# A change to a kernel

A Trainium2 kernel in raw Bass for eight cores. Each change is traced through the code before it is run; then its result is given, and at the end why.

## The reference

~~~python
import jax, jax.numpy as jnp
from jax import lax
import numpy as np
D_MODEL = 1024
BATCH = 1
SEQ = 16384
DEPTH = 1
DEC_BATCH = 8
DEC_SEQ = 32
PAST_LEN = 4096
CHUNK = 64
MIX_WIDTH = D_MODEL
CONV_WIDTH = MIX_WIDTH // 2
CONV_HEADS = 8
CONV_K = 3
CONV_HIST = CONV_K - 1
POOL_WIDTH = MIX_WIDTH - CONV_WIDTH
POOL_WINDOWS = (2, 4, 8, 16)
POOL_GROUPS = len(POOL_WINDOWS)
POOL_GROUP = POOL_WIDTH // POOL_GROUPS
POOL_HIST = max(POOL_WINDOWS) - 1
IN_COLS = 3 * CONV_WIDTH + POOL_WIDTH
D_FF = 4 * D_MODEL
PLE_DIM = 256
EPS = 1e-6
kernel_name = "hybrid_conv_pool_streaming_encoder_step"
def _rms(x, g):
    x32 = x.astype(jnp.float32)
    y = x32 * lax.rsqrt(jnp.mean(x32 * x32, axis=-1, keepdims=True) + EPS) * g.astype(jnp.float32)
    return y.astype(x.dtype)
def _conv_mix(bg, cg, v, hist, w_conv):
    L = v.shape[1]
    h = cg * v
    hp = jnp.concatenate([hist.astype(h.dtype), h], axis=1)
    conv = w_conv[0] * hp[:, :L] + w_conv[1] * hp[:, 1:L + 1] + w_conv[2] * hp[:, 2:]
    return bg * conv, hp[:, -CONV_HIST:]
def _pool_mix(u, hist, start, w_pool, pool_scale):
    Bn, L, _ = u.shape
    up = jnp.concatenate([hist.astype(u.dtype), u], axis=1)
    c = jnp.cumsum(up.astype(jnp.float32), axis=1)
    c = jnp.pad(c, ((0, 0), (1, 0), (0, 0)))
    pos = start + jnp.arange(L)
    means = []
    for g, w in enumerate(POOL_WINDOWS):
        sl = slice(g * POOL_GROUP, (g + 1) * POOL_GROUP)
        s = c[:, POOL_HIST + 1:, sl] - c[:, POOL_HIST + 1 - w:POOL_HIST + 1 - w + L, sl]
        cnt = jnp.minimum(pos + 1, w).astype(jnp.float32)
        means.append(s / cnt[None, :, None])
    mean = jnp.concatenate(means, axis=-1)
    d = (mean - u.astype(jnp.float32)).astype(u.dtype).reshape(Bn, L, POOL_GROUPS, POOL_GROUP)
    y = jnp.einsum('blgc,gcd->blgd', d, w_pool).reshape(Bn, L, POOL_WIDTH) * pool_scale
    return y, up[:, -POOL_HIST:]
def _layer(x, p, conv_hist, pool_hist, start, g_mix, w_in, w_conv, w_pool, pool_scale, w_out,
           g_mlp, w_up, w_down, g_ple, w_ple, w_ple_gate):
    h = _rms(x, g_mix)
    z = h @ w_in
    bg = z[..., :CONV_WIDTH]
    cg = z[..., CONV_WIDTH:2 * CONV_WIDTH]
    v = z[..., 2 * CONV_WIDTH:3 * CONV_WIDTH]
    u = z[..., 3 * CONV_WIDTH:]
    a, new_conv = _conv_mix(bg, cg, v, conv_hist, w_conv)
    b, new_pool = _pool_mix(u, pool_hist, start, w_pool, pool_scale)
    x = x + jnp.concatenate([a, b], axis=-1) @ w_out
    f = jax.nn.relu(_rms(x, g_mlp) @ w_up)
    x = x + (f * f) @ w_down
    x = x + (p @ w_ple) * jax.nn.sigmoid(_rms(x, g_ple) @ w_ple_gate)
    return x, new_conv, new_pool
def setup_inputs(seed: int = 0) -> dict:
    key = jax.random.key(seed)
    ks = jax.random.split(key, 24)
    f32 = jnp.float32
    nrm = lambda k, s, sc: jax.random.normal(k, s, f32) * sc
    gain = lambda k, s: 1.0 + 0.05 * jax.random.normal(k, s, f32)
    return {
        "x_prompt": nrm(ks[0], (BATCH, SEQ, D_MODEL), 1.0),
        "x_sample": nrm(ks[1], (DEC_BATCH, DEC_SEQ, D_MODEL), 1.0),
        "state_conv": nrm(ks[2], (DEPTH, DEC_BATCH, CONV_HIST, CONV_WIDTH), 1.0),
        "state_pool": nrm(ks[3], (DEPTH, DEC_BATCH, POOL_HIST, POOL_WIDTH), 1.0),
        "p_prompt": nrm(ks[4], (DEPTH, BATCH, SEQ, PLE_DIM), 1.0),
        "p_sample": nrm(ks[5], (DEPTH, DEC_BATCH, DEC_SEQ, PLE_DIM), 1.0),
        "g_mix": gain(ks[6], (DEPTH, D_MODEL)),
        "w_in": nrm(ks[7], (DEPTH, D_MODEL, IN_COLS), D_MODEL ** -0.5),
        "w_conv": nrm(ks[8], (DEPTH, CONV_K, CONV_WIDTH), CONV_K ** -0.5),
        "w_pool": nrm(ks[9], (DEPTH, POOL_GROUPS, POOL_GROUP, POOL_GROUP), POOL_GROUP ** -0.5),
        "pool_scale": gain(ks[10], (DEPTH, POOL_WIDTH)),
        "w_out": nrm(ks[11], (DEPTH, MIX_WIDTH, D_MODEL), MIX_WIDTH ** -0.5),
        "g_mlp": gain(ks[12], (DEPTH, D_MODEL)),
        "w_up": nrm(ks[13], (DEPTH, D_MODEL, D_FF), D_MODEL ** -0.5),
        "w_down": nrm(ks[14], (DEPTH, D_FF, D_MODEL), D_FF ** -0.5),
        "g_ple": gain(ks[15], (DEPTH, D_MODEL)),
        "w_ple": nrm(ks[16], (DEPTH, PLE_DIM, D_MODEL), PLE_DIM ** -0.5),
        "w_ple_gate": nrm(ks[17], (DEPTH, D_MODEL, D_MODEL), D_MODEL ** -0.5),
        "g_final": gain(ks[18], (D_MODEL,)),
    }
def reference(x_prompt, x_sample, state_conv, state_pool, p_prompt, p_sample, g_mix, w_in, w_conv,
              w_pool, pool_scale, w_out, g_mlp, w_up, w_down, g_ple, w_ple, w_ple_gate, g_final):
    xp = x_prompt
    xs = x_sample
    conv_p_list, pool_p_list, conv_s_list, pool_s_list = [], [], [], []
    zero_conv = jnp.zeros((x_prompt.shape[0], CONV_HIST, CONV_WIDTH), x_prompt.dtype)
    zero_pool = jnp.zeros((x_prompt.shape[0], POOL_HIST, POOL_WIDTH), x_prompt.dtype)
    for i in range(DEPTH):
        params = (g_mix[i], w_in[i], w_conv[i], w_pool[i], pool_scale[i], w_out[i],
                  g_mlp[i], w_up[i], w_down[i], g_ple[i], w_ple[i], w_ple_gate[i])
        xp, cp, pp = _layer(xp, p_prompt[i], zero_conv, zero_pool, 0, *params)
        xs, cs, ps = _layer(xs, p_sample[i], state_conv[i], state_pool[i], PAST_LEN, *params)
        conv_p_list.append(cp)
        pool_p_list.append(pp)
        conv_s_list.append(cs)
        pool_s_list.append(ps)
    y_prompt = _rms(xp, g_final)
    y_sample = _rms(xs, g_final)
    new_conv_prompt = jnp.stack(conv_p_list)
    new_pool_prompt = jnp.stack(pool_p_list)
    new_conv_sample = jnp.stack(conv_s_list)
    new_pool_sample = jnp.stack(pool_s_list)
    return (y_prompt, y_sample, new_conv_prompt, new_pool_prompt, new_conv_sample, new_pool_sample)
~~~

## The kernel

This version passes the check below. Parts that the changes do not touch are left out, as marked.

~~~python
import numpy as np
import concourse.bass as bass
import concourse.mybir as mybir
from concourse.bass_utils import run_bass_kernel_spmd
F32 = mybir.dt.float32
BF16 = mybir.dt.bfloat16
AF = mybir.ActivationFunctionType
ALU = mybir.AluOpType
NCORES = 8
D = 1024
KD = 8
NPT = 2048
NSAMP = 32
# ... lines 14 to 22 stand in the diff
EPS = 1e-6
WINDOWS = (2, 4, 8, 16)
ARENA_BYTES = 212736
ZORDER = [("u", 0), ("u", 1), ("u", 2), ("u", 3), ("v", 0), ("v", 1), ("c", 0), ("c", 1), ("b", 0), ("b", 1),
          ("v", 2), ("v", 3), ("c", 2), ("c", 3), ("b", 2), ("b", 3)]
# ... lines 28 to 31 left out
class Node:
    __slots__ = ("i", "engs", "fns", "cost", "preds", "succs", "dma", "flight", "sem", "late", "eng", "val", "table",
                 "store", "left", "ready")
class Prog:
    ENGS = ("pe", "act", "dve", "pool", "sp")
# ... lines 37 to 45 left out
    def _new_sem(self, name):
        cm = self.nc.semaphore(name)
# ... lines 48 to 53 left out
    def place(self, key, off, nbytes):
        lo, hi = off, off + nbytes
        mine = []
        for k, (a, b) in self.where.items():
            if a < hi and lo < b:
                mine.append(k)
                self.near[k].append(key)
        assert key not in self.where, key
        self.where[key] = (lo, hi)
        self.near[key] = mine
    def _note(self, engs, fns, cost, reads, writes):
        n = Node()
        n.i, n.engs, n.fns, n.cost = len(self.nodes), engs, fns, cost
        n.preds, n.succs, n.dma, n.flight, n.sem, n.table, n.store = set(), [], False, 0.0, None, None, False
# ... lines 68 to 83 left out
    def op(self, engs, fns, cost, reads=(), writes=(), table=None):
        if not isinstance(engs, tuple):
            engs = (engs,)
        if not isinstance(fns, (list, tuple)):
            fns = [fns]
        n = self._note(engs, list(fns), cost if isinstance(cost, tuple) else (cost,) * len(engs), reads, writes)
        n.table = table
        return n
    def dma(self, queue, fn, kb, reads=(), writes=(), store=False, after=()):
        n = self._note((queue,), [fn], (0.7,), reads, writes)
        n.preds.update(after)
        n.dma, n.flight, n.store = True, kb / 330.0, store
        n.sem = self._new_sem("d%d" % n.i)
        return n
# ... lines 98 to 103 left out
        at, t = {}, 10.0
# ... lines 105 to 109 left out
        for _ in range(5):
# ... lines 111 to 114 left out
    def _wires(self):
# ... lines 116 to 120 left out
        while queue:
# ... lines 122 to 125 left out
            for q in active:
                left[q] -= dt / len(active)
                if left[q] < 1e-6:
                    _, n = queue[q].pop(0)
# ... lines 130 to 134 left out
    def _pass(self, at, t):
# ... lines 136 to 149 left out
        place = {q: 0 for q in fixed}
# ... lines 151 to 158 left out
        order = {e: [] for e in self.ENGS}
        self.est = {}
        done = 0
        while done < len(nodes):
            best = None
            for e in self.ENGS:
                cand = None
                for n in pend[e]:
# ... lines 167 to 173 left out
                    key = (start, n.late + (1.5 if n.table not in (None, table) else 0.0), n.i)
# ... lines 175 to 178 left out
            key, n, e = best
# ... lines 180 to 207 left out
        self.order = order
    def emit(self, block):
# ... lines 210 to 217 left out
        def run(e):
            def body(h):
                seen = {}
                for n in self.order[e]:
# ... lines 222 to 235 left out
                    last.then_inc(n.sem, 16 if n.dma else 1)
# ... lines 237 to 243 left out
        block.scalar(run("act"))
        block.vector(run("dve"))
        block.tensor(run("pe"))
class Bump:
    def __init__(self, base, limit):
# ... lines 249 to 255 stand in the diff
        return o
def c_act(n):
    return 0.12 + 0.00094 * n
def c_dve(n):
    return 0.15 + 0.00105 * n
def c_acts(n):
    return 0.20 + 0.00097 * n
def c_dves(n):
    return 0.20 + 0.0014 * n
def c_dve2(n):
    return 0.15 + 0.0014 * n
def c_pool(n):
    return 0.12 + 0.0022 * n
def c_pools(n):
    return 0.10 + 0.00105 * n
def c_pe(n):
    return 0.0025 + n / 2400.0
def build_program(debug=False):
    nc = bass.Bass("TRN2", target_bir_lowering=False)
    def din(name, shape):
# ... lines 276 to 289 stand in the diff
    ps_cms = [nc.psum_tensor("ps%d" % i, [128, 512], F32) for i in range(8)]
    PS = [cm.__enter__() for cm in ps_cms]
    pg = Prog(nc)
    def vf32(off, n):
        return arena[:, off // 4: off // 4 + n]
    def vbf(off, n):
        return arena[:, off // 4: off // 4 + n // 2].bitcast(BF16)
    ACCB = 6
    bankrot, kept = [0], {ACCB, ACCB + 1}
    def nextbank():
        while bankrot[0] % 8 in kept:
            bankrot[0] += 1
        b = bankrot[0] % 8
# ... lines 303 to 309 stand in the diff
        X.append(vf32(o, KD * W[t]).rearrange("p (k n) -> p k n", k=KD))
# ... lines 311 to 318 stand in the diff
    sthist = cst[:, 80:148].rearrange("p (c n) -> p c n", c=4)
# ... lines 320 to 337 stand in the diff
        pg.place(("wout", h), wout_o + h * 8192, 8192)
    win_o = per.take(32768)
    win = vbf(win_o, 16384).rearrange("p (h k n) -> p h k n", h=8, k=KD)
    for h in range(8):
        pg.place(("win", h), win_o + h * 4096, 4096)
    R0 = per.p
    r = Bump(R0, ARENA_BYTES)
# ... lines 345 to 354 stand in the diff
    def make_ctx(tag, n):
        c = Ctx()
        c.tag = tag
        c.n = n
        c.off = {}
        def piece(name, k, size, dt=4):
            o = c.off[name] = r.take(k * size * dt)
            for i in range(k):
# ... lines 363 to 379 stand in the diff
    for i in range(2):
        pg.place(("up", i), up_o[i], 8192)
        pg.place(("dn", i), up_o[i] + 8192, 8192)
    wgate = vbf(wout_o, 8192).rearrange("p (k n) -> p k n", k=KD); pg.place(("wgate",), wout_o, 16384)
# ... lines 384 to 418 stand in the diff
            for k in range(KD):
                pg.op("act", lambda e, k=k: e.activation(out=HBUF[i][:, k, 0:n], in_=xs(t, k, self.full), func=AF.Copy,
                                                         scale=gcol[:, g, k:k + 1]),
# ... lines 422 to 428 stand in the diff
        def first(self):
# ... lines 430 to 447 stand in the diff
            self.src, self.sk = self.rt, self.rk
            adders = "pool" if self.full else ("pool", "dve")
# ... lines 450 to 456 stand in the diff
                for m in (2 * n, n):
# ... lines 458 to 464 stand in the diff
            t, n, b = self.t, self.n, nextbank()
            rt, rk = self.rt, self.rk = self.slot()
            ri = rk[1]
            for k in range(KD):
                self.square(k, ("act", "dve", "pool"))
# ... lines 470 to 472 left out
            ks = (0,) + tuple(range(top + 1, KD))
            for i, k in enumerate(ks):
                self.onesum(b, k, i == 0, i == len(ks) - 1)
            pg.op("act", lambda e: e.activation(out=rt[:, 0:1], in_=epsb[:, 0:1], func=AF.Exp), 0.2,
                  reads=[("tmp", i) for i in range(NTMP)], writes=[rk], table="exp")
            self.root(b)
# ... lines 479 to 485 stand in the diff
            def square(e):
                if e is nc.scalar:
                    return e.activation(out=self.at(k), in_=xs(t, k), func=AF.Square)
                return e.tensor_tensor(out=self.at(k), in0=xs(t, k), in1=xs(t, k), op=ALU.mult)
            pg.op(engs, square, tuple(cost[e] for e in engs), reads=[("x", t, k)], writes=[("sqk", k)])
# ... lines 491 to 493 left out
        def root(self, b):
            n, rt, rk = self.n, self.rt, self.rk
# ... lines 496 to 498 left out
        def S(self):
            n, b = self.n, nextbank()
            pg.op("pe", lambda e: e.matmul(PS[b][:, 0:n], lhsT=ones, rhs=self.src, start=True, stop=True), 4 * c_pe(n),
                  reads=[("ones",), self.sk], writes=[("ps", b)])
            self.end(b)
        def end(self, b):
            n, rt, rk = self.n, self.rt, self.rk
# ... lines 506 to 509 left out
        def finish(self, b, pooled):
            t, g, n = self.t, self.g, self.n
            rt, rk = self.slot()
# ... lines 513 to 522 left out
            for k in range(KD):
                if k in pooled:
                    pg.op("pool", lambda e, k=k: e.tensor_tensor(out=xs(t, k), in0=xs(t, k), in1=rt, op=ALU.mult),
                          c_pool(n), reads=[("x", t, k), rk], writes=[("x", t, k)])
                else:
                    pg.op("dve", lambda e, k=k: e.scalar_tensor_tensor(out=xs(t, k), in0=xs(t, k), scalar=gcol[:, g, k:k + 1],
                                                                       in1=PS[b][:, 0:n], op0=ALU.mult, op1=ALU.mult),
                          c_dve(n), reads=[("x", t, k), ("ps", b), ("cst",)], writes=[("x", t, k)])
# ... lines 531 to 537 stand in the diff
            for k in range(KD):
                if k in shared:
                    pg.op("act", lambda e, k=k: e.activation(out=xs(t, k), in_=xs(t, k), func=AF.Copy, scale=gcol[:, g, k:k + 1]),
                          c_acts(n), reads=[("x", t, k), ("cst",)], writes=[("x", t, k)])
                    pg.op("pool", lambda e, k=k: e.tensor_tensor(out=xs(t, k), in0=xs(t, k), in1=self.rt, op=ALU.mult),
                          c_pool(n), reads=[("x", t, k), self.rk], writes=[("x", t, k)])
                else:
                    pg.op("dve", lambda e, k=k: e.scalar_tensor_tensor(out=xs(t, k), in0=xs(t, k), scalar=gcol[:, g, k:k + 1],
                                                                       in1=self.rt, op0=ALU.mult, op1=ALU.mult),
                          c_dve2(n), reads=[("x", t, k), self.rk, ("cst",)], writes=[("x", t, k)])
# ... lines 548 to 560 stand in the diff
        fns = [lambda e, k=k: e.matmul(PS[b][:, 0:zn], lhsT=win[:, ch, k, half * 128:half * 128 + 128], rhs=HBUF[hi][:, k, 0:zn],
                                       start=(k == 0), stop=(k == 7)) for k in range(KD)]
        if split:
            for k in range(KD):
                pg.op("pe", fns[k], c_pe(zn), reads=[("win", ch), ("H", hi, k)], writes=[("ps", b)])
        else:
            pg.op("pe", fns, KD * c_pe(zn), reads=[("win", ch)] + [("H", hi, k) for k in range(KD)], writes=[("ps", b)])
        return b
    def zev(t, kind, c, b):
        for seg in segs(t):
# ... lines 571 to 577 stand in the diff
        mo = 0 if C is CP else LASTP
        z0 = p0 + hist
        if kind == "u":
            lead = 15 if hist else 0
            pg.op("dve", lambda e: e.tensor_tensor(out=C.U[:, c, 15 - lead:15 + n], in0=PS[b][:, z0 - lead:z0 + n],
                                                   in1=N.rt[:, z0 - lead:z0 + n], op=ALU.mult),
                  c_dve(n), reads=[("ps", b), N.rk], writes=[("U", T, c)])
            src, skey, L = C.U[:, c, :], ("U", T, c), n + 15
            for lev in range(c + 1):
                sh = 1 << lev
                lo = 15 if lev == c else (1 << (lev + 1)) - 1
# ... lines 589 to 592 left out
                src, skey = dst, ("S", T, lev % 2)
# ... lines 594 to 597 left out
            if hist:
                tmp = C.S[:, oth, 15:31]
# ... lines 600 to 623 left out
        else:
            pg.op("dve", lambda e: e.tensor_tensor(
                out=MIX[t % 2][:, c, mo:mo + n], in0=PS[b][:, z0:z0 + n], in1=C.acc[:, slot, 0:n], op=ALU.mult), c_dve(n),
                reads=[("ps", b), ("acc", T, slot)], writes=[("mix", t % 2, c)])
    def pmgroup(t, c):
        b = nextbank()
# ... lines 630 to 647 stand in the diff
        T = C.tag
        pg.op("dve", lambda e: e.tensor_copy(out=C.so[:, :, 0:2], in_=C.hcv[:, :, n:n + 2]), 0.1,
              reads=[("hcv", T, c) for c in range(4)], writes=[("so", T)])
        pg.op("dve", lambda e: e.tensor_copy(out=C.so[:, :, 2:17], in_=C.U[:, :, n:n + 15]), 0.15,
              reads=[("U", T, c) for c in range(4)] + [("so", T)], writes=[("so", T)])
        pg.dma("sp", lambda e: e.dma_start(out=dst.rearrange("p (c n) -> p c n", c=4), in_=C.so), 34, reads=[("so", T)], store=True)
    def load_up(j):
        pg.dma("pool", lambda e: e.dma_start(out=UPB[j % 2], in_=w_up[j % NB].rearrange("p (k n) -> p k n", k=KD)), 2048, writes=[("up", j % 2)])
    def load_dn(j):
        pg.dma("pool", lambda e: e.dma_start(out=DNB[j % 2], in_=w_down[j % NB].rearrange("p (k n) -> p k n", k=4)), 2048, writes=[("dn", j % 2)])
    rrot = [0]
# ... lines 659 to 689 stand in the diff
        return cple(t, d), cgate(t, d)
# ... lines 691 to 708 stand in the diff
    N3 = [Norm(t, 2) for t in range(NT)]
    NL = [Norm(t, 3) for t in range(NT)]
    def loadwin(h, after=()):
        return pg.dma("pool", lambda e: e.dma_start(out=win[:, h, :, :], in_=w_in[h].rearrange("p (k n) -> p k n", k=KD)), 1024,
# ... lines 713 to 723 stand in the diff
    pg.op("act", lambda e: e.activation(out=RT[3][:, 0:1], in_=epsb[:, 0:1], func=AF.Exp), 0.2, reads=[("epsb",)],
          writes=[("rt", 3)], table="exp")
    wq = [loadwin(h, [xq[0]] if h == 0 else ()) for h in range(8)]
    pg.dma("pool", lambda e: e.dma_start(out=wpl, in_=w_pool.rearrange("p (g n) -> p g n", g=4)), 128, writes=[("wpl",)])
    wo = [pg.dma("pool", lambda e, h=h: e.dma_start(out=wout[:, h, :, :], in_=w_out[h].rearrange("p (k n) -> p k n", k=KD)), 2048,
                 writes=[("wout", h)]) for h in range(2)]
# ... lines 730 to 749 left out
    def zrun(t, lo, hi):
        for i in range(lo, hi):
# ... lines 752 to 754 left out
            if 0 < t < NT - 1:
                if i == (6 if t == 1 else 3):
                    N1[t + 1].xg()
                    N1[t + 1].pre()
                if i == (13 if t == 1 else 10):
# ... lines 760 to 781 stand in the diff
    idle(2, 8)
    held = zhold(0, 0, 1)
    N1[0].quarter(sb, 2)
    N1[0].quarter(sb, 3)
# ... lines 786 to 801 left out
    L = NT - 1
# ... lines 803 to 808 left out
    def up(j, t):
        w = fw[0]
        fw[0] += 1
        for c in range(4):
            ugroup(j, t, w, c)
        return (j, w)
    def down(jw, t, mid=()):
        mid = dict(mid)
        for d in range(KD):
            dgroup(jw, t, d)
            for st in mid.get(d, ()):
                st()
    def gate(t, d):
# ... lines 822 to 848 stand in the diff
    def after(r):
        j = 0 if r < 0 else runs[r][0]
        for k, _ in runs[r + 1:]:
            if k % 2 == j % 2:
# ... lines 853 to 867 left out
    at(i + 2, 0, NL[3].pre)
    at(i + 2, 7, NL[3].S)
    for i, (r, j, t) in enumerate(steps):
        a = up(j, t)
# ... lines 872 to 879 stand in the diff
        if 0 <= q:
            if ph == 0:
                if 0 < g < 4:
                    NL[g - 1].y(range(KD))
                    if g + 1 < NT:
# ... lines 885 to 914 left out
    N, sb = NL[4], None
# ... lines 916 to 950 left out
def _rows(w, k):
    return np.ascontiguousarray(w.reshape(k, 128, -1).transpose(1, 0, 2).reshape(128, -1))
def kernel(x_prompt, x_sample, state_conv, state_pool, p_prompt, p_sample, g_mix, w_in, w_conv,
# ... lines 954 to 959 left out
    shared = {
# ... lines 961 to 964 left out
        "w_ple": _rows(f(w_ple)[0], 2), "w_gate": _rows(f(w_ple_gate)[0], 8),
        "w_pool": np.ascontiguousarray(f(w_pool)[0].transpose(1, 0, 2).reshape(128, 512)),
    }
    in_maps = []
    for c in range(NCORES):
# ... lines 970 to 985 stand in the diff
        return np.ascontiguousarray(a.reshape(128, 4, 17).transpose(2, 1, 0).reshape(17, 512))
    last = state(rs[NCORES - 1]["st_p"])
    each = np.stack([state(rs[c]["st_s"]) for c in range(NCORES)], axis=0)
    return (y_prompt.astype(np.float32), y_sample.astype(np.float32), last[None, None, 0:2], last[None, None, 2:17],
            each[None, :, 0:2], each[None, :, 2:17])
~~~

## The check

Each version is built for the chip and then run in the instruction-level simulator with its race detector on. The run must end, and the outputs must be finite and agree with the reference within bounds. A version can fail by a data race, a semaphore race, a deadlock, NaN or inf, wrong values, a read of memory that it has not written, or a refusal by the build. The simulator fills memory that was never written with NaN and refuses most reads of bytes that still belong to an earlier tile.

## Change 1, to the kernel above

~~~diff
--- before.py
+++ after.py
@@ -14,9 +14,12 @@
 NTOK = NPT + NSAMP
 NHALO = 16
 NT = 5
-TN = NTOK // NT
-TW0 = TN + NHALO
-LASTP = TN - NSAMP
+TS = (456, 432, 432, 432, 328)
+OFF = tuple(sum(TS[:t]) for t in range(NT + 1))
+assert OFF[NT] == NTOK
+TW0 = TS[0] + NHALO
+TM = max(TS)
+LASTP = TS[-1] - NSAMP
 DFF = 4096
 NB = 8
 FB = DFF // NB
@@ -249,7 +252,7 @@
         self.p = base
         self.limit = limit
     def take(self, nbytes):
-        nbytes = (nbytes + 63) // 64 * 64
+        nbytes = (nbytes + 31) // 32 * 32
         o = self.p
         self.p += nbytes
         assert self.p <= self.limit, ("SBUF arena overflow", self.p, self.limit)
@@ -276,14 +279,14 @@
         return nc.dram_tensor(name, list(shape), F32, kind="ExternalInput").ap()
     def dout(name, shape):
         return nc.dram_tensor(name, list(shape), F32, kind="ExternalOutput").ap()
-    xt0 = din("xt0", (128, KD * TW0)); xt = din("xt", (NT - 1, 128, KD * TN))
-    ppt = din("ppt", (NT, 128, 2 * TN))
+    xt = [din("xt%d" % t, (128, KD * (TS[t] if t else TW0))) for t in range(NT)]
+    ppt = [din("ppt%d" % t, (128, 2 * TS[t])) for t in range(NT)]
     cstd = din("cst", (128, NCST))
     w_in = din("w_in", (8, 128, 2048)); w_out = din("w_out", (2, 128, 4096))
     w_up = din("w_up", (NB, 128, 4096)); w_down = din("w_down", (NB, 128, 4096))
     w_ple = din("w_ple", (128, 2048)); w_gate = din("w_gate", (128, 8192))
     w_pool = din("w_pool", (128, 512))
-    yt = dout("yt", (NT, 128, KD * TN))
+    yt = [dout("yt%d" % t, (128, KD * TS[t])) for t in range(NT)]
     st_p = dout("st_p", (128, 68)); st_s = dout("st_s", (128, 68))
     arena_cm = nc.sbuf_tensor("arena", [128, ARENA_BYTES // 4], F32)
     arena = arena_cm.__enter__()
@@ -303,7 +306,7 @@
         bankrot[0] += 1
         return b
     per = Bump(0, ARENA_BYTES)
-    W = [TW0] + [TN] * (NT - 1)
+    W = [TW0] + list(TS[1:])
     X = []
     for t in range(NT):
         o = per.take(KD * W[t] * 4)
@@ -311,8 +314,8 @@
         for k in range(KD):
             pg.place(("x", t, k), o + k * W[t] * 4, W[t] * 4)
     HBUF, H_o = [], []
-    for i in range(3):
-        H_o.append(per.take(KD * TW0 * 2))
+    for i in range(2):
+        H_o.append(per.take(KD * W[i] * 2))
     o = per.take(NCST * 4); cst = vf32(o, NCST); pg.place(("cst",), o, NCST * 4)
     ccol = cst[:, 0:16]
     invc = cst[:, 16:80].rearrange("p (g n) -> p g n", g=4)
@@ -320,18 +323,20 @@
     gcol = cst[:, 148:180].rearrange("p (g k) -> p g k", g=4)
     o = per.take(512); ones = vf32(o, 128); pg.place(("ones",), o, 512)
     o = per.take(64); epsb = vf32(o, 16); pg.place(("epsb",), o, 64)
-    o = per.take(KD * TW0 * 4); SQA = vf32(o, KD * TW0)
-    SQ = SQA.rearrange("p (k n) -> p k n", k=KD)
+    o = per.take(KD * TM * 4); SQA = vf32(o, KD * TM)
+    SQ = SQA[:, 0:7 * TW0].rearrange("p (k n) -> p k n", k=7)
     for q in range(4):
-        pg.place(("sq", 0, q), o + q * 2 * TW0 * 4, 2 * TW0 * 4)
+        pg.place(("sq", 0, q), o + q * 2 * TM * 4, 2 * TM * 4)
     for k in range(KD):
-        pg.place(("sqk", k), o + k * TW0 * 4, TW0 * 4)
+        pg.place(("sqk", k), o + k * TM * 4, TM * 4)
+    for k in range(7):
+        pg.place(("sqf", k), o + k * TW0 * 4, TW0 * 4)
     RT = []
     for i in range(4):
         o = per.take(TW0 * 4); RT.append(vf32(o, TW0)); pg.place(("rt", i), o, TW0 * 4)
     RM = []
-    for t in range(NT):
-        o = per.take(TN * 4); RM.append(vf32(o, TN)); pg.place(("rm", t), o, TN * 4)
+    for t in range(3):
+        o = per.take(TS[t] * 4); RM.append(vf32(o, TS[t])); pg.place(("rm", t), o, TS[t] * 4)
     wout_o = per.take(16384)
     wout = vbf(wout_o, 8192).rearrange("p (h k n) -> p h k n", h=2, k=KD)
     for h in range(2):
@@ -345,10 +350,10 @@
     MIX = []
     mix_o = r.p
     for w in range(2):
-        o = r.take(KD * TN * 2)
-        MIX.append(vbf(o, KD * TN).rearrange("p (k n) -> p k n", k=KD))
+        o = r.take(KD * TS[w] * 2)
+        MIX.append(vbf(o, KD * TS[w]).rearrange("p (k n) -> p k n", k=KD))
         for k in range(KD):
-            pg.place(("mix", w, k), o + k * TN * 2, TN * 2)
+            pg.place(("mix", w, k), o + k * TS[w] * 2, TS[w] * 2)
     o = r.take(1024); wpl = vbf(o, 512).rearrange("p (g n) -> p g n", g=4); pg.place(("wpl",), o, 1024)
     class Ctx:
         pass
@@ -363,17 +368,21 @@
                 pg.place((name, tag, i), o + i * size * dt, size * dt)
             v = vf32(o, k * size) if dt == 4 else vbf(o, k * size)
             return v.rearrange("p (k n) -> p k n", k=k)
+        c.S = piece("S", 2, n + 15)
+        c.vS = piece("vS", 2, n + 2)
         c.U = piece("U", 4, n + 15)
         c.hcv = piece("hcv", 4, n + 2)
-        c.vS = piece("vS", 2, n + 2)
         c.acc = piece("acc", 2, n)
-        c.S = piece("S", 2, n + 15)
         c.dT = piece("dT", 4, n, 2)
         c.so = vf32(so_o, 68).rearrange("p (c n) -> p c n", c=4); pg.place(("so", tag), so_o, 272)
         return c
-    so_o = r.take(68 * 4)
-    CP = make_ctx("p", TN)
+    CP_o = r.p
+    so_o = ARENA_BYTES - 320
+    CP = make_ctx("p", TM)
     CS = make_ctx("s", NSAMP)
+    HA = (0, 1, 0, 1, 0)
+    HB = (2, 1, 0, 3, 4)
+    HTILE = (2, 1, 0, 3, 4)
     up_o = [win_o, win_o + 16384]
     UPB = [vbf(q, 4096).rearrange("p (k n) -> p k n", k=KD) for q in up_o]
     DNB = [vbf(q + 8192, 4096).rearrange("p (k n) -> p k n", k=4) for q in up_o]
@@ -384,35 +393,37 @@
     FT, TMP = [], []
     NFT, NTMP = 4, 6
     for w in range(NFT):
-        o = mix_o + ((w + 2) % 4) * 4 * TN * 2
-        FT.append(vbf(o, 4 * TN).rearrange("p (k n) -> p k n", k=4))
+        o = mix_o + ((w + 2) % 4) * 4 * TM * 2
+        FT.append(vbf(o, 4 * TM).rearrange("p (k n) -> p k n", k=4))
         for k in range(4):
-            pg.place(("fT", w, k), o + k * TN * 2, TN * 2)
-    H_o.append(CP.off["U"])
-    H_o.append(CP.off["U"] + KD * TN * 2)
+            pg.place(("fT", w, k), o + k * TM * 2, TM * 2)
+    assert mix_o + 16 * TM * 2 <= CP_o
+    q = Bump(CP_o, ARENA_BYTES)
+    H_o.append(q.take(KD * TS[HTILE[2]] * 2))
+    for s in range(NTMP):
+        o = q.take(TM * 4); TMP.append(vf32(o, TM)); pg.place(("tmp", s), o, TM * 4)
+    for i in range(3, 5):
+        H_o.append(q.take(KD * TS[HTILE[i]] * 2))
     for i in range(5):
-        w = TW0 if i < 3 else TN
+        w = W[i] if i < 2 else TS[HTILE[i]]
         HBUF.append(vbf(H_o[i], KD * w).rearrange("p (k n) -> p k n", k=KD))
         for k in range(KD):
             pg.place(("H", i, k), H_o[i] + k * w * 2, w * 2)
-    q = Bump(H_o[4] + KD * TN * 2, ARENA_BYTES)
-    for s in range(NTMP):
-        o = q.take(TN * 4); TMP.append(vf32(o, TN)); pg.place(("tmp", s), o, TN * 4)
     o = q.take(4096); wple = vbf(o, 2048).rearrange("p (k n) -> p k n", k=2); pg.place(("wple",), o, 4096)
     PT = []
     for s in range(2):
-        o = q.take(2 * TN * 2); PT.append(vbf(o, 2 * TN).rearrange("p (k n) -> p k n", k=2)); pg.place(("pT", s), o, 2 * TN * 2)
-    HA = (0, 1, 0, 1, 0)
-    HB = (2, 1, 0, 3, 4)
+        w = TS[s]
+        o = q.take(2 * w * 2); PT.append(vbf(o, 2 * w).rearrange("p (k n) -> p k n", k=2)); pg.place(("pT", s), o, 2 * w * 2)
     def xs(t, k, full=False):
         return X[t][:, k, :] if full or t else X[0][:, k, NHALO:TW0]
     def hs(t, k):
-        return HBUF[HB[t]][:, k, 0:TN]
+        return HBUF[HB[t]][:, k, 0:TS[t]]
     rtrot = [0]
+    FQ = ((0, 1), (2, 3), (4, 5), (6, 1))
     class Norm:
         def __init__(self, t, stage):
             self.t, self.g, self.full = t, stage, stage == 0
-            self.n = W[t] if self.full else TN
+            self.n = W[t] if self.full else TS[t]
         def xg(self):
             t, g, n = self.t, self.g, self.n
             i = (HA if self.full else HB)[t]
@@ -422,7 +433,7 @@
                       c_acts(n), reads=[("x", t, k), ("cst",)], writes=[("H", i, k)])
         def slot(self):
             if self.g == 1:
-                return RM[self.t], ("rm", self.t)
+                return RM[self.t % 3][:, 0:self.n], ("rm", self.t % 3)
             i = rtrot[0] % 4
             rtrot[0] += 1
             return RT[i][:, 0:self.n], ("rt", i)
@@ -430,18 +441,20 @@
             n = self.n
             self.rt, self.rk = self.slot()
             for q in range(4):
-                key, k = ("sq", 0, q), 2 * q
-                def square(e, k=k):
+                k, (a, b) = 2 * q, FQ[q]
+                out = SQ[:, min(a, b):max(a, b) + 1:abs(a - b), 0:n]
+                def square(e, k=k, out=out):
                     if e is nc.vector:
-                        return e.tensor_tensor(out=SQ[:, k:k + 2, 0:n], in0=X[0][:, k:k + 2, :], in1=X[0][:, k:k + 2, :], op=ALU.mult)
-                    return e.activation(out=SQ[:, k:k + 2, 0:n], in_=X[0][:, k:k + 2, :], func=AF.Square)
-                pg.op(("act", "dve"), square, (c_act(2 * n), c_dves(2 * n)), reads=[("x", 0, k), ("x", 0, k + 1)], writes=[key])
-                pg.op("dve", lambda e, k=k: e.tensor_tensor(out=SQ[:, k, 0:n], in0=SQ[:, k, 0:n], in1=SQ[:, k + 1, 0:n], op=ALU.add),
-                      c_dves(n), reads=[key], writes=[key])
+                        return e.tensor_tensor(out=out, in0=X[0][:, k:k + 2, :], in1=X[0][:, k:k + 2, :], op=ALU.mult)
+                    return e.activation(out=out, in_=X[0][:, k:k + 2, :], func=AF.Square)
+                pg.op(("act", "dve"), square, (c_act(2 * n), c_dves(2 * n)), reads=[("x", 0, k), ("x", 0, k + 1)],
+                      writes=[("sqf", a), ("sqf", b)])
+                pg.op("dve", lambda e, a=a, b=b: e.tensor_tensor(out=SQ[:, a, 0:n], in0=SQ[:, a, 0:n], in1=SQ[:, b, 0:n], op=ALU.add),
+                      c_dves(n), reads=[("sqf", a), ("sqf", b)], writes=[("sqf", a)])
         def quarter(self, b, q):
-            n = self.n
-            pg.op("pe", lambda e: e.matmul(PS[b][:, 0:n], lhsT=ones, rhs=SQ[:, 2 * q, 0:n], start=(q == 0), stop=(q == 3)), 4 * c_pe(n),
-                  reads=[("ones",), ("sq", 0, q)], writes=[("ps", b)])
+            n, a = self.n, FQ[q][0]
+            pg.op("pe", lambda e: e.matmul(PS[b][:, 0:n], lhsT=ones, rhs=SQ[:, a, 0:n], start=(q == 0), stop=(q == 3)), 4 * c_pe(n),
+                  reads=[("ones",), ("sqf", a)], writes=[("ps", b)])
         def pre(self):
             t, n = self.t, self.n
             self.rt, self.rk = self.slot()
@@ -450,7 +463,7 @@
             cost = lambda m: c_pool(m) if self.full else (c_pool(m), c_dves(m))
             xv = X[t] if self.full or t else X[0][:, :, NHALO:TW0]
             for h in range(2):
-                base, keys = 4 * h * TW0, [("sq", 0, 2 * h), ("sq", 0, 2 * h + 1)]
+                base, keys = 4 * h * TM, [("sq", 0, 2 * h), ("sq", 0, 2 * h + 1)]
                 pg.op("act", lambda e, h=h, base=base: e.activation(out=SQA[:, base:base + 4 * n].rearrange("p (k n) -> p k n", k=4),
                                                                     in_=xv[:, 4 * h:4 * h + 4, :], func=AF.Square),
                       c_act(4 * n), reads=[("x", t, 4 * h + i) for i in range(4)], writes=keys)
@@ -458,7 +471,7 @@
                     pg.op(adders, lambda e, m=m, base=base: e.tensor_tensor(out=SQA[:, base:base + m], in0=SQA[:, base:base + m],
                                                                             in1=SQA[:, base + m:base + 2 * m], op=ALU.add),
                           cost(m), reads=keys, writes=keys)
-            pg.op(adders, lambda e: e.tensor_tensor(out=self.rt, in0=SQA[:, 0:n], in1=SQA[:, 4 * TW0:4 * TW0 + n], op=ALU.add),
+            pg.op(adders, lambda e: e.tensor_tensor(out=self.rt, in0=SQA[:, 0:n], in1=SQA[:, 4 * TM:4 * TM + n], op=ALU.add),
                   cost(n), reads=[("sq", 0, q) for q in range(4)], writes=[self.rk])
         def late(self):
             top = 5
@@ -479,7 +492,7 @@
             pg.op("act", lambda e: e.activation(out=RT[(ri + 1) % 4][:, 0:1], in_=epsb[:, 0:1], func=AF.Sigmoid), 0.2,
                   reads=[rk], writes=[("rt", (ri + 1) % 4)], table="sigmoid")
         def at(self, k):
-            return SQA[:, k * TW0:k * TW0 + self.n]
+            return SQA[:, k * TM:k * TM + self.n]
         def square(self, k, engs):
             t, n = self.t, self.n
             cost = {"act": c_act(n), "dve": c_dves(n), "pool": c_pool(n)}
@@ -531,7 +544,7 @@
             for ks in ((0, 1), (2, 3), (4, 5), (6,), (7,)):
                 lo, hi = ks[0], ks[-1] + 1
                 pg.dma("sp", lambda e, lo=lo, hi=hi: e.dma_start(
-                    out=yt[t][:, lo * TN:hi * TN].rearrange("p (k n) -> p k n", k=hi - lo), in_=X[t][:, lo:hi, :]), (hi - lo) * TN / 2.0,
+                    out=yt[t][:, lo * n:hi * n].rearrange("p (k n) -> p k n", k=hi - lo), in_=X[t][:, lo:hi, :]), (hi - lo) * n / 2.0,
                     reads=[("x", t, k) for k in ks], store=True)
         def y(self, shared=()):
             t, g, n = self.t, self.g, self.n
@@ -548,13 +561,13 @@
                 if k % 2 == 1:
                     src = X[t][:, k - 1:k + 1, NHALO:TW0] if t == 0 else X[t][:, k - 1:k + 1, :]
                     pg.dma("sp", lambda e, k=k, src=src: e.dma_start(
-                        out=yt[t][:, (k - 1) * TN:(k + 1) * TN].rearrange("p (k n) -> p k n", k=2), in_=src), 2 * TN / 2.0,
+                        out=yt[t][:, (k - 1) * n:(k + 1) * n].rearrange("p (k n) -> p k n", k=2), in_=src), n,
                         reads=[("x", t, k - 1), ("x", t, k)], store=True)
     def segs(t):
         if t == 0:
-            return [(CP, 0, TN, NHALO)]
+            return [(CP, 0, TS[0], NHALO)]
         if t < NT - 1:
-            return [(CP, 0, TN, 0)]
+            return [(CP, 0, TS[t], 0)]
         return [(CP, 0, LASTP, 0), (CS, LASTP, NSAMP, 0)]
     def zmm(t, kind, c, split=False):
         b, (ch, half), zn, hi = nextbank(), CHUNK_OF[(kind, c)], W[t], HA[t]
@@ -571,7 +584,7 @@
             zevac(t, kind, c, b, c % 2, N1[t], *seg)
         if t < NT - 1 and kind in ("u", "c"):
             name, buf, n = ("U", CP.U, 15) if kind == "u" else ("hcv", CP.hcv, 2)
-            pg.op("act", lambda e: e.copy(out=buf[:, c, 0:n], in_=buf[:, c, TN:TN + n]), 0.22,
+            pg.op("act", lambda e: e.copy(out=buf[:, c, 0:n], in_=buf[:, c, TS[t]:TS[t] + n]), 0.22,
                   reads=[(name, "p", c)], writes=[(name, "p", c)])
     def zevac(t, kind, c, b, slot, N, C, p0, n, hist):
         T = C.tag
@@ -630,18 +643,18 @@
         ss = segs(t)
         pg.op("pe", [lambda e, C=C, n=n, mo=(0 if C is CP else LASTP): e.matmul(PS[b][:, mo:mo + n], lhsT=wpl[:, c, :], rhs=C.dT[:, c, 0:n],
                                                                                start=True, stop=True) for C, _, n, _ in ss],
-              c_pe(TN), reads=[("wpl",)] + [("dT", C.tag, c) for C, _, _, _ in ss], writes=[("ps", b)])
-        pg.op("act", lambda e: e.activation(out=MIX[t % 2][:, 4 + c, :], in_=PS[b][:, 0:TN], func=AF.Copy, scale=ccol[:, 12 + c:13 + c]),
-              c_act(TN), reads=[("ps", b), ("cst",)], writes=[("mix", t % 2, 4 + c)])
+              c_pe(TS[t]), reads=[("wpl",)] + [("dT", C.tag, c) for C, _, _, _ in ss], writes=[("ps", b)])
+        pg.op("act", lambda e: e.activation(out=MIX[t % 2][:, 4 + c, 0:TS[t]], in_=PS[b][:, 0:TS[t]], func=AF.Copy, scale=ccol[:, 12 + c:13 + c]),
+              c_act(TS[t]), reads=[("ps", b), ("cst",)], writes=[("mix", t % 2, 4 + c)])
     def addback(t, d, b):
-        pg.op("dve", lambda e: e.tensor_tensor(out=xs(t, d), in0=xs(t, d), in1=PS[b][:, 0:TN], op=ALU.add), c_dve(TN),
+        pg.op("dve", lambda e: e.tensor_tensor(out=xs(t, d), in0=xs(t, d), in1=PS[b][:, 0:TS[t]], op=ALU.add), c_dve(TS[t]),
               reads=[("ps", b), ("x", t, d)], writes=[("x", t, d)])
     def ogroup(t, d):
         b = nextbank()
         order = (4, 5, 6, 7, 0, 1, 2, 3)
-        pg.op("pe", [lambda e, k=k, ki=ki: e.matmul(PS[b][:, 0:TN], lhsT=wout[:, d // 4, k, (d % 4) * 128:(d % 4) * 128 + 128],
-                                                    rhs=MIX[t % 2][:, k, :], start=(ki == 0), stop=(ki == 7))
-                     for ki, k in enumerate(order)], KD * c_pe(TN),
+        pg.op("pe", [lambda e, k=k, ki=ki: e.matmul(PS[b][:, 0:TS[t]], lhsT=wout[:, d // 4, k, (d % 4) * 128:(d % 4) * 128 + 128],
+                                                    rhs=MIX[t % 2][:, k, 0:TS[t]], start=(ki == 0), stop=(ki == 7))
+                     for ki, k in enumerate(order)], KD * c_pe(TS[t]),
               reads=[("mix", t % 2, k) for k in range(KD)] + [("wout", d // 4)], writes=[("ps", b)])
         addback(t, d, b)
     def state_out(C, n, dst):
@@ -659,31 +672,31 @@
     def ugroup(j, t, w, c):
         b, rs, hi = nextbank(), rrot[0] % NTMP, HB[t]
         rrot[0] += 1
-        pg.op("pe", [lambda e, k=k: e.matmul(PS[b][:, 0:TN], lhsT=UPB[j % 2][:, k, c * 128:(c + 1) * 128], rhs=hs(t, k),
-                                             start=(k == 0), stop=(k == 7)) for k in range(KD)], KD * c_pe(TN),
+        pg.op("pe", [lambda e, k=k: e.matmul(PS[b][:, 0:TS[t]], lhsT=UPB[j % 2][:, k, c * 128:(c + 1) * 128], rhs=hs(t, k),
+                                             start=(k == 0), stop=(k == 7)) for k in range(KD)], KD * c_pe(TS[t]),
               reads=[("up", j % 2)] + [("H", hi, k) for k in range(KD)], writes=[("ps", b)])
-        pg.op("dve", lambda e: e.scalar_tensor_tensor(out=TMP[rs], in0=PS[b][:, 0:TN], scalar=0.0, in1=RM[t], op0=ALU.max, op1=ALU.mult),
-              c_dve(TN), reads=[("ps", b), ("rm", t)], writes=[("tmp", rs)])
-        pg.op("act", lambda e: e.activation(out=FT[w % NFT][:, c, :], in_=TMP[rs], func=AF.Square), c_act(TN),
+        pg.op("dve", lambda e: e.scalar_tensor_tensor(out=TMP[rs][:, 0:TS[t]], in0=PS[b][:, 0:TS[t]], scalar=0.0, in1=RM[t % 3][:, 0:TS[t]], op0=ALU.max, op1=ALU.mult),
+              c_dve(TS[t]), reads=[("ps", b), ("rm", t % 3)], writes=[("tmp", rs)])
+        pg.op("act", lambda e: e.activation(out=FT[w % NFT][:, c, 0:TS[t]], in_=TMP[rs][:, 0:TS[t]], func=AF.Square), c_act(TS[t]),
               reads=[("tmp", rs)], writes=[("fT", w % NFT, c)])
     def dgroup(jw, t, d):
         b = nextbank()
         prs = [(j, w, k) for j, w in jw for k in range(4)]
-        pg.op("pe", [lambda e, i=i, j=j, w=w, k=k: e.matmul(PS[b][:, 0:TN], lhsT=DNB[j % 2][:, k, d * 128:(d + 1) * 128],
-                                                            rhs=FT[w % NFT][:, k, :], start=(i == 0), stop=(i == len(prs) - 1))
-                     for i, (j, w, k) in enumerate(prs)], len(prs) * c_pe(TN),
+        pg.op("pe", [lambda e, i=i, j=j, w=w, k=k: e.matmul(PS[b][:, 0:TS[t]], lhsT=DNB[j % 2][:, k, d * 128:(d + 1) * 128],
+                                                            rhs=FT[w % NFT][:, k, 0:TS[t]], start=(i == 0), stop=(i == len(prs) - 1))
+                     for i, (j, w, k) in enumerate(prs)], len(prs) * c_pe(TS[t]),
               reads=[("fT", w % NFT, k) for _, w, k in prs] + [("dn", j % 2) for j, _ in jw], writes=[("ps", b)])
         addback(t, d, b)
     def cple(t, d):
         bp = nextbank()
-        pg.op("pe", [lambda e, k=k: e.matmul(PS[bp][:, 0:TN], lhsT=wple[:, k, d * 128:(d + 1) * 128], rhs=PT[t % 2][:, k, :],
-                                             start=(k == 0), stop=(k == 1)) for k in range(2)], 2 * c_pe(TN),
+        pg.op("pe", [lambda e, k=k: e.matmul(PS[bp][:, 0:TS[t]], lhsT=wple[:, k, d * 128:(d + 1) * 128], rhs=PT[t % 2][:, k, 0:TS[t]],
+                                             start=(k == 0), stop=(k == 1)) for k in range(2)], 2 * c_pe(TS[t]),
               reads=[("pT", t % 2), ("wple",)], writes=[("ps", bp)])
         return bp
     def cgate(t, d, ks=range(KD), bg=None):
         hi, bg = HB[t], nextbank() if bg is None else bg
-        pg.op("pe", [lambda e, k=k: e.matmul(PS[bg][:, 0:TN], lhsT=wgate[:, k, d * 128:(d + 1) * 128], rhs=hs(t, k),
-                                             start=(k == 0), stop=(k == 7)) for k in ks], len(ks) * c_pe(TN),
+        pg.op("pe", [lambda e, k=k: e.matmul(PS[bg][:, 0:TS[t]], lhsT=wgate[:, k, d * 128:(d + 1) * 128], rhs=hs(t, k),
+                                             start=(k == 0), stop=(k == 7)) for k in ks], len(ks) * c_pe(TS[t]),
               reads=[("H", hi, k) for k in ks] + [("wgate",)], writes=[("ps", bg)])
         return bg
     def cmm(t, d):
@@ -691,18 +704,18 @@
     def cev(t, d, banks, inps=False):
         (bp, bg), qs, N = banks, rrot[0] % NTMP, N3[t]
         rrot[0] += 1
-        pg.op("dve", lambda e: e.tensor_tensor(out=TMP[qs], in0=PS[bg][:, 0:TN], in1=N.rt, op=ALU.mult), c_dve(TN),
+        pg.op("dve", lambda e: e.tensor_tensor(out=TMP[qs][:, 0:TS[t]], in0=PS[bg][:, 0:TS[t]], in1=N.rt, op=ALU.mult), c_dve(TS[t]),
               reads=[("ps", bg), N.rk], writes=[("tmp", qs)])
-        pg.op("act", lambda e: e.activation(out=TMP[qs], in_=TMP[qs], func=AF.Sigmoid), c_act(TN),
+        pg.op("act", lambda e: e.activation(out=TMP[qs][:, 0:TS[t]], in_=TMP[qs][:, 0:TS[t]], func=AF.Sigmoid), c_act(TS[t]),
               reads=[("tmp", qs)], writes=[("tmp", qs)], table="sigmoid")
-        out, key = (PS[bp][:, 0:TN], ("ps", bp)) if inps else (TMP[qs], ("tmp", qs))
-        pg.op("dve", lambda e: e.tensor_tensor(out=out, in0=PS[bp][:, 0:TN], in1=TMP[qs], op=ALU.mult), c_dve(TN),
+        out, key = (PS[bp][:, 0:TS[t]], ("ps", bp)) if inps else (TMP[qs][:, 0:TS[t]], ("tmp", qs))
+        pg.op("dve", lambda e: e.tensor_tensor(out=out, in0=PS[bp][:, 0:TS[t]], in1=TMP[qs][:, 0:TS[t]], op=ALU.mult), c_dve(TS[t]),
               reads=[("ps", bp), ("tmp", qs)], writes=[key])
         pg.op("dve" if inps else "pool" if t == NT - 1 else ("pool", "dve"),
               lambda e: e.tensor_tensor(out=xs(t, d), in0=xs(t, d), in1=out, op=ALU.add),
-              c_dve(TN) if inps else c_pool(TN) if t == NT - 1 else (c_pool(TN), c_dves(TN)), reads=[key, ("x", t, d)], writes=[("x", t, d)])
+              c_dve(TS[t]) if inps else c_pool(TS[t]) if t == NT - 1 else (c_pool(TS[t]), c_dves(TS[t])), reads=[key, ("x", t, d)], writes=[("x", t, d)])
     def loadp(t):
-        pg.dma("pool", lambda e: e.dma_start(out=PT[t % 2], in_=ppt[t].rearrange("p (k n) -> p k n", k=2)), 416,
+        pg.dma("pool", lambda e: e.dma_start(out=PT[t % 2][:, :, 0:TS[t]], in_=ppt[t].rearrange("p (k n) -> p k n", k=2)), 416,
                writes=[("pT", t % 2)])
     N1 = [Norm(t, 0) for t in range(NT)]
     N2 = [Norm(t, 1) for t in range(NT)]
@@ -713,11 +726,11 @@
                       writes=[("win", h)], after=after)
     def loadx(t, after):
         return [pg.dma("sp", lambda e, hf=hf: e.dma_start(out=X[t][:, 4 * hf:4 * hf + 4, :],
-                                                          in_=xt[t - 1][:, 4 * hf * TN:(4 * hf + 4) * TN].rearrange("p (k n) -> p k n", k=4)),
-                       4 * TN / 2.0, writes=[("x", t, 4 * hf + i) for i in range(4)], after=after) for hf in range(2)]
+                                                          in_=xt[t][:, 4 * hf * TS[t]:(4 * hf + 4) * TS[t]].rearrange("p (k n) -> p k n", k=4)),
+                       4 * TS[t] / 2.0, writes=[("x", t, 4 * hf + i) for i in range(4)], after=after) for hf in range(2)]
     pg.dma("sp", lambda e: e.dma_start(out=cst, in_=cstd), 90, writes=[("cst",)])
     xq = [pg.dma("sp", lambda e, q=q: e.dma_start(out=X[0][:, 2 * q:2 * q + 2, :],
-                                                  in_=xt0[:, 2 * q * TW0:(2 * q + 2) * TW0].rearrange("p (k n) -> p k n", k=2)),
+                                                  in_=xt[0][:, 2 * q * TW0:(2 * q + 2) * TW0].rearrange("p (k n) -> p k n", k=2)),
                  1.2 * TW0, writes=[("x", 0, 2 * q), ("x", 0, 2 * q + 1)]) for q in range(4)]
     pg.op("dve", lambda e: e.memset(epsb, EPS), 0.1, writes=[("epsb",)])
     pg.op("dve", lambda e: e.memset(ones, 1.0 / D), 0.1, writes=[("ones",)])
@@ -760,22 +773,23 @@
                     N1[t + 1].S()
             if t == NT - 1:
                 if i == 0:
+                    N2[1].xg()
+                    N2[1].pre()
+                if i == 6:
+                    N2[1].S()
+                if i == 8:
+                    N2[0].pre()
+                if i == 14:
                     N2[0].xg()
-                    N2[0].pre()
-                    N2[1].xg()
-                if i == 6:
+                if i == 15:
                     N2[0].S()
-                if i == 8:
-                    N2[1].pre()
-                if i == 15:
-                    N2[1].S()
     N1[0].xg()
     N1[0].first()
     sb = nextbank()
     kept.add(sb)
     def idle(k, m):
-        pg.op("pe", [lambda e: e.matmul(PS[ACCB + 1][:, 0:TN], lhsT=HBUF[HA[0]][:, k, 0:128], rhs=HBUF[HA[0]][:, k, 0:TN],
-                                        start=True, stop=True)] * m, m * c_pe(TN), reads=[("H", HA[0], k)], writes=[("ps", ACCB + 1)])
+        pg.op("pe", [lambda e: e.matmul(PS[ACCB + 1][:, 0:TS[0]], lhsT=HBUF[HA[0]][:, k, 0:128], rhs=HBUF[HA[0]][:, k, 0:TS[0]],
+                                        start=True, stop=True)] * m, m * c_pe(TS[0]), reads=[("H", HA[0], k)], writes=[("ps", ACCB + 1)])
     N1[0].quarter(sb, 0)
     idle(0, 6)
     N1[0].quarter(sb, 1)
@@ -822,27 +836,23 @@
         cev(t, d, cmm(t, d))
     N2[2].xg()
     N2[2].pre()
-    a0 = up(0, 0)
+    a1 = up(0, 1)
     for c in range(4):
         pmgroup(L, c)
-    a1 = up(0, 1)
+    a0 = up(0, 0)
     N2[2].S()
     for d in range(KD):
         ogroup(L, d)
-    down([a0], 0)
+    down([a1], 1)
     pg.dma("pool", lambda e: e.dma_start(out=wgate, in_=w_gate.rearrange("p (k n) -> p k n", k=KD)), 4096, writes=[("wgate",)])
     pg.dma("pool", lambda e: e.dma_start(out=wple, in_=w_ple.rearrange("p (k n) -> p k n", k=2)), 1024, writes=[("wple",)])
     loadp(0)
     loadp(1)
     a2 = up(0, 2)
     load_up(2)
-    N2[3].xg()
-    N2[4].xg()
-    N2[3].pre()
-    down([a1], 1)
-    N2[3].S()
+    down([a0], 0)
     prev = (a2, 2)
-    runs = [(j, (0, 1, 2)) for j in range(1, NB)] + [(j, (3, 4)) for j in range(3)] + [(j, (3,)) for j in range(3, NB)]
+    runs = [(j, (1, 0, 2)) for j in range(1, NB)] + [(j, (3, 4)) for j in range(3)] + [(j, (3,)) for j in range(3, NB)]
     runs += [(j, (4,)) for j in range(NB - 1, 2, -1)]
     steps = [(r, j, t) for r, (j, ts) in enumerate(runs) for t in ts]
     A = next(i for i, (r, j, t) in enumerate(steps) if t == 3)
@@ -872,8 +882,16 @@
         if (i + 1 == len(steps) or steps[i + 1][0] != r) and after(r) is not None:
             load_up(after(r))
         if i == 1:
+            N2[3].xg()
+        if i == 3:
+            N2[4].xg()
+        if i == A - 3:
+            N2[3].pre()
+        if i == A - 2:
             N2[4].pre()
-        if i == 3:
+        if i == A - 1:
+            N2[3].S()
+        if i == A:
             N2[4].S()
         q = i - A
         g, ph = q // 4, q % 4
@@ -970,16 +988,19 @@
         m = dict(shared)
         halo = xpr[c * NPT - NHALO:c * NPT] if c > 0 else np.zeros((NHALO, D), np.float32)
         tok = np.concatenate([xpr[c * NPT:(c + 1) * NPT], xsm[c]], axis=0)
-        m["xt0"] = _rows(np.concatenate([halo, tok[:TN]], axis=0).T, KD)
-        m["xt"] = np.stack([_rows(tok[t * TN:(t + 1) * TN].T, KD) for t in range(1, NT)])
+        for t in range(NT):
+            rows = tok[OFF[t]:OFF[t + 1]]
+            m["xt%d" % t] = _rows((rows if t else np.concatenate([halo, rows], axis=0)).T, KD)
         pt = np.concatenate([ppr[c * NPT:(c + 1) * NPT], psmp[c]], axis=0)
-        m["ppt"] = np.stack([_rows(pt[t * TN:(t + 1) * TN].T, 2) for t in range(NT)])
+        for t in range(NT):
+            m["ppt%d" % t] = _rows(pt[OFF[t]:OFF[t + 1]].T, 2)
         m["cst"] = _cst(c, f(w_conv)[0], f(pool_scale)[0], sc[c], spl[c], gains)
         in_maps.append(m)
     nc = build_program()
     res = run_bass_kernel_spmd(nc, in_maps, core_ids=list(range(NCORES)))
     rs = res.results
-    ys = [np.asarray(rs[c]["yt"]).reshape(NT, 128, KD, TN).transpose(0, 3, 2, 1).reshape(NTOK, D) for c in range(NCORES)]
+    ys = [np.concatenate([np.asarray(rs[c]["yt%d" % t]).reshape(128, KD, TS[t]).transpose(2, 1, 0).reshape(TS[t], D)
+                          for t in range(NT)], axis=0) for c in range(NCORES)]
     y_prompt = np.concatenate([y[:NPT] for y in ys], axis=0)[None]
     y_sample = np.stack([y[NPT:] for y in ys], axis=0)
     def state(a):
~~~

### Trace

1. The hunks, in order.
- Constants: `TS = (456, 432, 432, 432, 328)` replaces `TN` = 416; `OFF`, `TM` = 456, `TW0` = 472, `LASTP` = 296.
- `Bump.take` rounds to 32 bytes instead of 64.
- DRAM: one `xt`, `ppt`, `yt` tensor per tile.
- Persistent SBUF: `W`, two instead of three persistent H buffers, `SQA` with pitch `TM`, a seven-slot view `SQ` with keys `sqf`, and three `RM` slots instead of five.
- Region after `R0`: `MIX` pitches, `make_ctx` order, `so_o` at the arena end, `FT` pitch, and `H[2]`, `TMP`, `H[3]`, `H[4]`, `wple`, `PT` laid from `CP_o`.
- `Norm`: `slot` gives `RM[t % 3]`; `first` and `quarter` go through `FQ`; `pre` and `at` use `TM`.
- Widths become `TS[t]` in z, pool, out, up, down, gate, stores and loads.
- `zrun` for the last tile: N2[1] is prepared before N2[0].
- Main order: `up(0, 1)` before `up(0, 0)`; runs become `(j, (1, 0, 2))`; the N2[3] and N2[4] calls move into the step loop.
- Host packing and unpacking follow `OFF`.

2. Sizes. 456+3*432+328 = 2080, and `NTOK` = 2048+32 = 2080. The widest PSUM output is 472 fp32, inside the 512 of one bank. `LASTP` = 296, and 296+32 = 328 fills tile 4.

3. Persistent space in bytes. X: 15104+3*13824+10496 = 67072. H0 and H1: 7552+6912, to 81536. `cst` has at least 180 columns; taking 180 gives 736, to 82272. `ones` and `epsb`: to 82848. `SQA`: 14592, to 97440. `RT`: 4*1888, to 104992. `RM`: 1824+1728+1728, to 110272. `wout` and `win`: 49152, so `R0` = 159424. `NCST` itself is not printed, so this sum rests on 180.

4. Mix phase. `MIX`: 7296+6912, to 173632; `wpl` to 174656 = `CP_o`. CP with n=456: S 3776, vS 3680, U 7552, hcv 7328, acc 3648, dT 3648, ending at 204288. CS adds 384+288+768+544+256+256 = 2496, ending at 206784. `so_o` = 212416 lies above that, and its 272 bytes end at 212688.

5. MLP phase from 174656. H[2] 7296 to 181952; six TMP of 1824 to 192896; H[3] 6912 to 199808; H[4] 5248 to 205056; `wple` to 209152; PT 1824+1728 to 212704. The limit is 212736, so it fits with 32 bytes spare. `FT` needs 16*456*2 = 14592, and `CP_o - mix_o` is 15232, so the new assert holds.

6. Does H[2], now over CP's S and vS, destroy live data? `N2[0].xg()` is at `i == 14` of the last tile, where ZORDER is ("b", 2). The b eviction reads `C.acc`, which starts at 196992, past H[2]. The c entries end at i=13. The issuing lines 752-754 are left out, so any lag is not visible, but the printed indices agree.

7. Does `up(0, 1)` before `pmgroup(L, c)` damage `dT` or `wpl`? TMP covers 181952 to 192896 and `dT` starts at 200640. The first up takes w=0, so FT slot 2, bytes 7296..10944 of the mix area, inside MIX[1]; tile 4 uses MIX[0]. `up(0, 0)` takes w=1, bytes 10944..14592, which overlaps `wpl` at 14208, and it comes after the four pmgroups. The reorder serves that overlap. `place` records it in `near`.

8. `first`: is slot 1 reused safely? q=0 squares into 0 and 1 and adds 1 into 0. q=3 has (a, b) = (6, 1), so the slice is 1:7:5, slots 1 and 6, and the add puts the sum in 6. The q=3 write names `("sqf", 1)`, which the earlier add reads, so it is ordered behind it. `quarter` reads slots 0, 2, 4, 6. 7*472 = 3304 is within 8*456 = 3648 elements. This closes.

9. Widths through shared slots. H[1] (432) carries z tiles 1 and 3 and MLP tile 1. H[0] (472) carries z tiles 0, 2, 4 and MLP tile 2 (432). PT[0] holds at most 456, PT[1] 432. `RM[0]` (456) serves tiles 0 and 3, `RM[1]` (432) tiles 1 and 4. FT and TMP reads are cut to `0:TS[t]`, the width just written. No unwritten column is read there.

10. RM lifetimes. Five slots became three: `return RM[self.t % 3][:, 0:self.n], ("rm", self.t % 3)`. Tile 3 shares RM[0] with tile 0, and tile 4 shares RM[1] with tile 1. The writers are `pre`, whose last op has `out=self.rt ... writes=[self.rk]`, and later `S` through `end`. The reader is each `ugroup`: `in1=RM[t % 3][:, 0:TS[t]]`. Question: is every up of tile 0 issued before `N2[3].pre()`, and every up of tile 1 before `N2[4].pre()`?

11. The step list. `runs` starts with `(j, (1, 0, 2))` for j = 1..7, which is 21 steps. Step 0 is (j=1, t=1), step 1 (1, 0), step 2 (1, 2). A middle trip, steps 9..11, is j=4 with t = 1, 0, 2. The last trip is step 18 = (7, t=1), step 19 = (7, t=0), step 20 = (7, t=2). Step 21 is the first with t == 3, so `A` = 21.

12. The calls in the loop body come after `a = up(j, t)`. `if i == A - 3: N2[3].pre()` fires at i=18, just after up(7, 1). `if i == A - 2: N2[4].pre()` fires at 19, after up(7, 0). `N2[3].S()` fires at 20 and `N2[4].S()` at 21.

13. N2[4] uses RM[1], whose last tile-1 reader was up(7, 1) at step 18; its write at 19 is safe. N2[3] uses RM[0], and up(7, 0) at step 19 still has to read it. At step 18 `pre` overwrites RM[0][:, 0:432] with tile 3's sum of squares. Nothing printed restores tile 0's root before step 19. The pair would suit the order 0, 1, 2, but the runs were changed to 1, 0, 2.

14. Is this a race? The keys agree: the writer names ("rm", 0) and ugroup reads ("rm", 0). Dependencies follow the call order in which nodes are noted, so the overwrite comes first and the read second, ordered by a semaphore. The race detector has nothing to report, and no cycle arises. The stale value is simply the wrong tensor.

15. Size of the error. The right factor is the reciprocal root mean square, of order one or less. The value present is a per-partition sum of eight squares of tile 3's x, typically around ten. ugroup multiplies by it and then applies `AF.Square`, so the last F block (j=7) of tile 0 is inflated by a factor of a hundred or more on columns 0..431. `down` adds that into X[0]. The later norms only rescale, so `y_prompt` for those tokens on every core is far off, yet finite.

16. Remaining places. N2[3].xg at i=1 writes H[3] (192896..199808) over hcv and acc; N2[4].xg at i=3 writes H[4] over dT, whose last reader is `pmgroup(L, c)` before the loop. `loadp(1)` overlaps `so`; the `state_out` calls are in omitted lines, and none is printed between `N2[2].xg()` and the loop. Host slices use `OFF` consistently, and the `yt` reshape matches the stored layout.

17. Weighing. Space closes with 32 bytes spare on the stated `NCST`, and the overlaps are declared, which speaks against a refusal, a race or a deadlock. The RM[0] overwrite at step 18 ahead of up(7, 0) at step 19 follows from printed lines and holds on every schedule. The forecast is a run that ends with finite, wrong values in tile 0.

Verdict before the run: it gives wrong values (chance of passing: 4 in 100).

### Result

The version gave wrong values.

~~~text
output 0 (1, 16384, 1024): relative error 5.920e-01 (under 2e-2 is asked for); farthest at (0, 2329, 126): 3.739254951477051 for -3.6816341876983643
output 1 (8, 32, 1024): relative error 3.931e-03 (under 2e-2 is asked for); farthest at (7, 10, 157): 0.6890795826911926 for 0.6700559258460999
output 2 (1, 1, 2, 512): relative error 3.203e-03 (under 2e-2 is asked for); farthest at (0, 0, 0, 143): 2.071998119354248 for 2.089416265487671
output 3 (1, 1, 15, 512): relative error 2.323e-03 (under 2e-2 is asked for); farthest at (0, 0, 1, 73): 0.541752278804779 for 0.5320824980735779
output 4 (1, 8, 2, 512): relative error 3.335e-03 (under 2e-2 is asked for); farthest at (0, 7, 1, 10): -4.722723960876465 for -4.6985673904418945
output 5 (1, 8, 15, 512): relative error 2.336e-03 (under 2e-2 is asked for); farthest at (0, 1, 4, 78): 1.8680927753448486 for 1.8580069541931152
~~~

## Trying a fix

Steps 10 to 15, decided by 13, found this. Output 0, error 5.920e-01, is farthest at row 2329: core 1, token 281, tile 0, inside the 432 columns overwritten in `RM[0]`. Outputs 1 to 5 hold. `N2[3].pre` must follow the last tile-0 up; `N2[4].pre` may precede it.

~~~diff
--- before.py
+++ after.py
@@ -887,7 +887,7 @@
             N2[4].xg()
         if i == A - 3:
+            N2[4].pre()
+        if i == A - 2:
             N2[3].pre()
-        if i == A - 2:
-            N2[4].pre()
         if i == A - 1:
             N2[3].S()
~~~

At step 18 up(7, 1) has read `RM[1]` before N2[4] writes it; at 19 up(7, 0) has read `RM[0]` before N2[3] writes it. N2[3].S at 20 still precedes tile 3's first up at 21, and N2[4].S at 21 precedes tile 4's at 22. Both `pre` calls share `SQA` under declared keys. No byte or bank count changes. A fault in tile 0 hidden by the large error remains the small risk. Chance of passing: 95 in 100.

The patched version passed the check.

The pass confirms that the wrong values of output 0 came from the shared `RM` slot; the patched version was not run on a chip. The patch cures the fault: each first write to `RM[0]` and `RM[1]` by the later tile now follows the last up of the earlier one. It keeps the three slots and the tile order 1, 0, 2. It gives up one step of distance between `N2[3].pre()` and `N2[3].S()`. The printed code shows no other place to mend.

## Why change 1 failed

The deciding rule comes from the code: `_note` receives reads and writes in call order, and writer and reader carry the same key. The accesses are therefore ordered, only in the wrong order, which gives finite wrong values and no race report. The lines of `_note` that turn the keys into predecessors are left out; that they order accesses by call is taken from the trace, and the run, which reported wrong values and no race, fits it. Before the change every tile had its own `RM`, so no later norm could overwrite a factor still in use. A chip following the same ordered program would compute the same wrong factor, so it is harmed too (not run).

The trace in hindsight. Steps 10 to 13 decided it, and step 14 rightly excluded a race by the common key. The recount of the byte sums, 159424, 174656, 206784 and 212704, agrees.

Two side remarks are wrong, though neither bears on the verdict. Step 1 says that the N2[3] and N2[4] calls move into the step loop, but `N2[4].pre()` and `N2[4].S()` already stood there, at i = 1 and i = 3; only the N2[3] calls and `N2[4].xg()` moved in. Step 7 says that the reorder serves the overlap with `wpl`, but the second up, with w=1, already came after the four pmgroups before the change; the swap only changed which tile it serves.

The result fits step 15. The patched version keeps the same layout and passes, which supports the closures in steps 3 to 9. Step 3 took 180 columns for `NCST`, which is not printed. Step 6 leaned on unprinted issuing lines in `zrun`, and step 16 on unprinted `state_out` calls. The trace named no second fault, and the run of the patched version showed none.

To carry over. When per-tile buffers are folded into fewer shared slots, or the order of the tiles or calls that use such slots changes, list the last reader of each slot and check that the next tile's first write, here `pre` rather than `S`, is called after it. Matching dependency keys keep the calls in order but do not make that order right.
